# A change to a kernel

A Trainium2 kernel in raw Bass. Each change is traced through the code before it is run; then its result is given, and at the end why.

## The inputs

From the reference program:

~~~python
D_MODEL = 1024
BATCH = 1
SEQ = 256
DEPTH = 2
GRID_W = 64
CTX_LEN = 256
N_MIXERS = 2
N_POOL_GROUPS = 4
POOL_WINDOWS = (2, 4, 8, 16)
POOL_GROUP_DIM = D_MODEL // N_POOL_GROUPS
HEAD_DIM = 128
N_Q_HEADS = D_MODEL // HEAD_DIM
N_KV_HEADS = 2
Q_PER_KV = N_Q_HEADS // N_KV_HEADS
QKV_DIM = (N_Q_HEADS + 2 * N_KV_HEADS) * HEAD_DIM
ROPE_THETA = 10000.0
Q_BLOCK = 128
D_FF = 4 * D_MODEL
N_MOD = 6
EPS = 1e-6
N_POOL_LAYERS = (DEPTH + 1) // 2
N_ATTN_LAYERS = DEPTH // 2
DEPTH_2 = 4
N_MIXERS_2 = 3
HEAD_DIM_2 = 64
PLE_DIM = 256
D_FF_2 = 4 * D_MODEL
NORM_EPS = 1e-6
NEG_INF = -1e30
REL_BUCKETS = 32
REL_MAX_DIST = 128
REL_HEADS = D_MODEL // HEAD_DIM_2
DA_HEADS = D_MODEL // (2 * HEAD_DIM_2)
DA_IN = 3 * D_MODEL
NSA_HEADS = D_MODEL // HEAD_DIM_2
NSA_KV_GROUPS = 4
NSA_GROUP_SIZE = NSA_HEADS // NSA_KV_GROUPS
NSA_CMP_LEN = 32
NSA_CMP_STRIDE = 16
NSA_CMP_HIDDEN = 256
NSA_SEL_LEN = 64
NSA_TOP_N = 16
NSA_WINDOW = 512
NSA_Q_CHUNK = 64
NSA_FORCE_SCORE = 1e4
def setup_inputs(seed=0):
    out = dict(first_inputs(seed))
    for name, value in second_inputs(seed + 1).items():
        if name != "x":
            out[name + "_2"] = value
    return out
def setup_inputs(seed=0):
    import zlib
    import numpy as np
    out = dict(_drawn_inputs(seed))
    spreads = {}
    factors = {'g_q': 8.0, 'g_k': 8.0, 'da_subln_2': 3.255}
    for name, (base, spread) in spreads.items():
        noise = np.random.default_rng([zlib.crc32(name.encode()), seed]).standard_normal(out[name].shape)
        drawn = base * np.exp(spread * noise) if base else spread * noise
        out[name] = __import__('jax').numpy.asarray(drawn.astype(out[name].dtype))
    for name, factor in factors.items():
        out[name] = (out[name] * factor).astype(out[name].dtype)
    return out
~~~

## The kernel

This version passes the check below. Parts that the changes do not touch are left out, as marked.

~~~python
import math
from contextlib import ExitStack
import numpy as np
import concourse.bass as bass
from concourse import mybir
from concourse.alu_op_type import AluOpType as ALU
F32 = mybir.dt.float32
F32R = mybir.dt.float32r
ACT = mybir.ActivationFunctionType
AX = mybir.AxisListType
P = 128
D = 1024
KT = D // P
SEQ = 256
# ... lines 15 to 18 left out
HALF = 64
# ... lines 20 to 31 left out
def shape_constants():
# ... lines 33 to 54 left out
    return {
# ... lines 56 to 64 left out
        "k_swap": np.eye(P, dtype=np.float32)[:, (np.arange(P) + HALF) % P].copy(),
        "k_modsel": np.array([[1, 0], [0, 1], [1, 0], [0, 1], [1, 1]], np.float32),
    }
STEPS = {
# ... lines 69 to 72 left out
    "scalar_preparation": ("cond_tanh", "vector_cols", "square0", "h_rows", "pooled_cols", "diff_hi", "wp_hi", "r_row", "ple_hi", "lam_exp"),
    "scalar_layer1": ("y0_first", "v1_rows", "head_square", "k1_normed", "q1_normed", "k1_cols", "q1_cols"),
    "scalar_sparse": ("shifted", "blk_hi", "gelu_in", "gelu_tanh", "hid_cols", "kc_cols", "gate_cols", "gate_tanh", "nsa_v", "nsa_k_swapped", "cmp_exp", "pc_cols"),
    "scalar_forgetting": ("forget_cols", "forget_steps"),
    "vector_preparation": ("cond_steps", "cond_split", "sel_rows", "wp_lo", "diff_full0", "diff_full1", "bias_rows", "mod_cols", "pre_scale", "gate_gain", "cols_full", "diag_r", "diag", "diff_lo", "ple_lo", "ple_mixed"),
    "vector_layer1": ("rope_scaled", "rotate_swap", "rotate_cos", "rotated", "k1_rotated", "k1_ctx", "q1_rotated", "score1_top", "recip1"),
    "vector_sparse": ("blk_full", "blk_lo", "wg_hi", "wg_split", "gelu", "half_r", "gate_half", "spread_hid", "v_block", "cmp_bias", "cmp_biased", "cmp_max",
# ... lines 80 to 86 stand in the diff
class Ticks:
    def __init__(self, make):
        self.make, self.semaphores, self.count, self.value = make, {}, {}, {}
    def begin(self):
        self.count = {}
    def mark(self, signal, *key, by=1):
        name = SHARED.get(signal, signal)
        if name not in self.semaphores:
            self.semaphores[name] = self.make(name)
        self.count[name] = self.count.get(name, 0) + by
        self.value[(signal,) + key] = (self.semaphores[name], self.count[name])
        return self.semaphores[name], by
    def also(self, event, same):
        self.value[event] = self.value[same]
    def at(self, signal, *key):
        return self.value.get((signal,) + key, (None, 0))
# ... lines 103 to 110 left out
        self.engine, self.passed = engine, {}
    def wait_ge(self, semaphore, value):
        if self.passed.get(semaphore.name, 0) < value:
            self.passed[semaphore.name] = value
            self.engine.wait_ge(semaphore, value)
def view(base, offset, dims):
    return bass.AP(base.tensor, base.offset + offset, [list(base.ap[0])] + [list(d) for d in dims])
# ... lines 118 to 131 left out
def _build(nc, A, out, ctx):
    sb = lambda name, shape, dt=F32: ctx.enter_context(nc.sbuf_tensor(name, shape, dt))
    ticks = Ticks(lambda name: ctx.enter_context(nc.semaphore(name)))
    mark, at = ticks.mark, ticks.at
# ... lines 136 to 147 left out
    ctx_rows, _ = with_twin("ctx_rows", [P, TT, D])
# ... lines 149 to 160 left out
    r_row = sb("r_row", [P, SEQ])
# ... lines 162 to 172 left out
    bank = lambda i: psum[:, i, :]
# ... lines 174 to 251 left out
    minus_half = scalars(32)
# ... lines 253 to 275 left out
    cond_in = view(vector_cols[:, :], 0, [[1, KT], [KT, 2]])
# ... lines 277 to 285 left out
    def y_banks(t):
        return view(bank(2 * t), 0, [[1, D]])
    seqs = [x_rows, ctx_rows]
# ... lines 289 to 302 left out
    slim_both = lambda k, ts: view(slim_h, k * SEQ + ts.start, [[KT * SEQ, 2], [1, ts.stop - ts.start]])
# ... lines 304 to 332 left out
    blocks = lambda a, t: a[:, 0:P] if t == 0 else a[:, P:3 * P]
    mask8 = lambda t: mask_src[:, P:SEQ] if t == 0 else mask_src[:, :]
    spare_e = [square_out[:, a * 384:a * 384 + 384] for a in range(2)]
    p_rows = work[:, 0:512].rearrange("p (t n) -> p t n", t=TT)
    p_split = [twin(work[:, 512 + o:1024 + o].rearrange("p (k n) -> p k n", k=2)) for o in (0, 512)]
    ple_y = ctx_rows
    ple_tanh = lambda i, t, ch: work[:, 8192 * (i == 1) + t * D + ch * 512:8192 * (i == 1) + t * D + ch * 512 + 512]
    LAST_SCORE = [("score", 0, 7, 1), ("score", 1, 15, 1), ("score", 2, 15), ("score", 3, 7, 1)]
    X_BEFORE = ["mlp1", "ple0", "ple1", "ple2"]
# ... lines 342 to 347 stand in the diff
    da_o = work[:, 9216:11264].rearrange("p (t n) -> p t n", t=TT)
    lam_in = work[:, 11264:11520]
    da_sq = work[:, 11264:12288]
    fox_q, fox_k = (work[:, o:o + 4096].rearrange("p (a h n) -> p a h n", a=2, h=KT) for o in (0, 4096))
    empty = lambda par: slice(HALF - par * HALF, P - par * HALF)
    decay_row = lambda par, n: slice(HALF - par * HALF + n, HALF - par * HALF + n + 1)
    fox_v = work[:, 8192:11264].rearrange("p (t g n) -> p t g n", t=TT, g=8)
    fox_e = [work[:, 11264 + a * 384:11648 + a * 384] for a in range(2)] + spare_e
    fox_p = [view(ctx_rows[:, :, :], a * 384, [[1, 384]]) for a in range(4)]
# ... lines 357 to 363 left out
    G, R = 4, 4
    nsa_q = qk_cols[0]
# ... lines 366 to 371 left out
    pc_cols = ctx_rows[:, 0, 512:1024].rearrange("p (m n) -> p m n", m=2)
    v_block = ctx_rows[:, 1, :].rearrange("p (m h d) -> p m h d", m=2, h=8)
# ... lines 374 to 377 left out
    blk_h, blk_l = (ctx_rows[:, t, :].rearrange("p (k n) -> p k n", k=16) for t in range(2))
# ... lines 379 to 383 left out
    by_head = lambda a: view(a, 0, [[NC, 32], [1, NC]])
    m32, s32 = stats2[:, 0:32], stats2[:, 32:64]
    spread = lambda a: view(a, 0, [[1, 32], [0, NC]])
    def tensor_program(e, w):
        freed = [None] * 8
        chunk = [0]
        def mm(out_, lhs, rhs, start, stop):
            return e.matmul(out_, lhs, rhs, start=start, stop=stop, skip_group_check=True)
# ... lines 392 to 395 left out
        def peek(later=0):
            n = chunk[0] + later
            w.wait_ge(*at("chunk_lo", n))
            return n, chunk_parts(n)
        def take():
            got = peek()
            chunk[0] += 1
            return got
        def turn_vectors(part, rows):
            w.wait_ge(*at("at_ident"))
            w.wait_ge(*at("at_vectors", part))
            bank_wait(0)
            e.transpose(bank(0)[:, 0:rows], vector_rows[0:rows, :], ident[0:rows, 0:rows]).then_inc(*mark("vectors_turned", part))
            freed[0] = ("vector_cols", part)
        def half_modulation(layer, m, ch):
            for k_half in range(2):
# ... lines 412 to 414 left out
                for k in range(4):
                    for p, part in enumerate(parts):
                        last = k == 3 and p == 1
                        step = mm(bank(ch)[0:4, :], cond[:, k_half * 4 + k, :], part[:, k, :], k_half == 0 and k == 0 and p == 0, k_half == 1 and last)
                step.then_inc(*mark("chunk_used", n))
            freed[ch] = ("mods_row", layer, m, ch)
        def mod_rows(signal, key, layer, m, slot, which, first_bank):
            for ch in range(2):
# ... lines 423 to 426 left out
                step = mm(bank(first_bank + ch), sel_rows[:, which, :], half(mods[:, slot, :], ch), True, True)
            step.then_inc(*mark(signal, *key))
        def mod_to_cols(layer, m, slot):
# ... lines 430 to 434 left out
            for k in range(KT):
                step = mm(bank(2)[:, 2 * k:2 * k + 2], mods[:, slot, k * P:(k + 1) * P], mod_select[:, :], True, True)
            step.then_inc(*mark("mod_turned", layer, m))
            freed[2] = ("mod_cols", layer, m)
        def to_cols(key, rows, first_bank):
            for b in range(KT // 2):
                bk = first_bank + b
                bank_wait(bk)
                for j in range(2):
                    k = 2 * b + j
                    for t in range(TT):
                        w.wait_ge(*at("diag", key, t))
                        step = mm(bank(bk)[:, (2 * j + t) * P:(2 * j + t + 1) * P], rows[:, t, k * P:(k + 1) * P], diag[:, t, :], True, True)
# ... lines 448 to 459 left out
        def rows_product(cols, n_k, key, ready, first_bank=0, begin=True, end=True, first_k=0, second_tile=None):
# ... lines 461 to 466 left out
            for group in groups:
# ... lines 468 to 489 left out
                else:
                    step.then_inc(*mark("chunk_used", chunks[-1][0]))
# ... lines 492 to 505 left out
        def mlp(key, cols_key):
            for q in range(QUARTERS + 1):
                if q < QUARTERS:
                    for n in range(KT // 2):
# ... lines 510 to 515 left out
                        step.then_inc(*mark("chunk_used", c))
# ... lines 517 to 554 left out
        def layer0_mixer():
# ... lines 556 to 569 left out
            mm(bank(3)[0:16, 0:BIAS_W], rel, onehot, True, True).then_inc(*mark("bias_product"))
# ... lines 571 to 585 left out
        def last_quarter():
            q, taken = QUARTERS - 1, []
            for pair in range(2):
                for ch in range(2):
                    for n in range(2):
# ... lines 591 to 604 left out
                        if pair == 1:
                            if n == 0:
                                step.then_inc(*mark("chunk_used", used))
                            else:
                                ticks.also(("chunk_used", used), ("y0", q, ch, 3))
        def layer0_mlp():
# ... lines 611 to 619 left out
                        hidden_tile(bank(4 + j)[:, ts], parts, [c[:, :, ts] for c in cols], lambda b: ("cols", "mlp0.0", b), j)
            for q in range(QUARTERS):
# ... lines 622 to 628 left out
                        step = hidden_tile(bank(bk)[:, ts], parts, [c[:, :, ts] for c in cols], lambda b: ("cols", "mlp0.1", b), j)
# ... lines 630 to 644 left out
                for ch in range(2):
                    for n in range(2):
                        used, parts = take()
                        for i in range(4):
                            if n == 0:
                                bank_wait(i)
                            for j in range(4):
                                w.wait_ge(*at("hid0", q, 4 * n + j))
                                for m, (lhs, rhs) in enumerate(three([c[:, 4 * n + j, i * P:(i + 1) * P] for c in (f0_h, f0_l)], [c[:, j, :] for c in parts])):
                                    step = mm(bank(i), lhs, rhs, n == 0 and j == 0 and m == 0, n == 1 and j == 3 and m == 2)
# ... lines 655 to 657 left out
                        if n == 0:
                            step.then_inc(*mark("chunk_used", used))
                        else:
                            ticks.also(("chunk_used", used), ("y0", q, ch, 3))
        def project(tiles, banks, chunks, cols_key, signal, *key):
            for i in tiles:
                bk = banks[i]
                bank_wait(bk)
                for c, (_, parts) in enumerate(chunks):
                    for j in range(4):
                        w.wait_ge(*at("cols", cols_key, 2 * c + j // 2))
                        for m, (lhs, rhs) in enumerate(three([h[:, 4 * c + j, i * P:(i + 1) * P] for h in (wide_h, wide_l)], [h[:, j, :] for h in parts])):
                            step = mm(bank(bk), lhs, rhs, c == 0 and j == 0 and m == 0, c == 1 and j == 3 and m == 2)
                step.then_inc(*mark(signal, *key, i))
        def layer1_attention():
            def queries(c):
                chunks = [take(), take()]
                project(range(TT), (Q1_BANK[c], Q1_BANK[c] + 1), chunks, "attn1.0", "q1", c)
                for n, _ in chunks:
                    ticks.also(("chunk_used", n), ("q1", c, 1))
# ... lines 678 to 691 left out
            to_cols("attn1.1", ctx_rows, 0)
# ... lines 693 to 700 left out
            for c, _ in chunks:
                ticks.also(("chunk_used", c), ("kv1", 3))
# ... lines 703 to 711 left out
            def scores(i):
# ... lines 713 to 716 left out
                mm(bank(bk), q1_cols[:, h, t * P:(t + 1) * P], k1_cols[:, h // (HQ // HKV), :], True, True).then_inc(*mark("score1", i))
# ... lines 718 to 726 left out
            def values(i):
# ... lines 728 to 734 left out
                for k in range(AT):
                    step = mm(bank(ok)[:, 0:SEQ], kv_rows[:, k, v * P:(v + 1) * P], p1_cols[:, h % 2, k, :], k == 0, k == AT - 1)
# ... lines 737 to 742 left out
        def columns_product(i, signal, key, cols_key, n, bk=None):
            c, parts = take()
            bk = 4 + n % 4 if bk is None else bk
            bank_wait(bk)
            for j in range(2):
                step = hidden_tile(bank(bk)[:, j * SEQ:(j + 1) * SEQ], parts, (slim_h, slim_l), lambda b: ("cols", cols_key, b), j)
            step.then_inc(*mark("chunk_used", c))
            if (n == 1 and signal == "qk_cols") or (n == 0 and signal == "nsa_natural"):
                for t in range(TT):
                    w.wait_ge(*at("diag_r", i, t))
                    bank_wait(1)
                    step = mm(bank(1)[:, t * P:(t + 1) * P], diag[:, t, :], ident[:, :], True, True)
                    step.then_inc(*mark("r_turned", i, t))
                freed[1] = ("r_row", i)
            freed[bk] = (signal,) + key
        def wide_values(i, cols_key, signal, second_tile):
            for ch in range(2):
                chunks = [take(), take()]
                for t in range(TT):
                    bk = 2 * ch + t
                    bank_wait(bk)
                    for k_half, (_, parts) in enumerate(chunks):
                        for j in range(4):
                            w.wait_ge(*at("cols", cols_key, t, 2 * k_half + j // 2))
                            for m, (lhs, rhs) in enumerate(three([x[:, 4 * k_half + j, t * P:(t + 1) * P] for x in (slim_h, slim_l)], [x[:, j, :] for x in parts])):
                                step = mm(bank(bk), lhs, rhs, k_half == 0 and j == 0 and m == 0, k_half == 1 and j == 3 and m == 2)
# ... lines 769 to 772 left out
                for c, _ in chunks:
                    ticks.also(("chunk_used", c), ("v_product", i, ch, 1))
# ... lines 775 to 778 left out
                for t in range(TT):
                    step = e.transpose(bank(bk)[:, (2 * k + t) * P:(2 * k + t + 1) * P], p_rows[:, t, k * P:(k + 1) * P], ident[:, :])
            step.then_inc(*mark("ple_turned", i))
            freed[bk] = ("ple_lo", i)
        def differential(i, a, cols_key, second_tile):
            wide_values(i, cols_key, "da_v", second_tile)
            for n in range(8):
# ... lines 786 to 796 stand in the diff
                bk = 6 + h % 2
                w.wait_ge(*at("da_mixed", i, h))
                bank_wait(bk)
                for b in range(3):
                    step = e.transpose(bank(bk)[:, b * P:(b + 1) * P], da_e[h % 4][0][:, b * P:(b + 1) * P], ident[:, :])
                step.then_inc(*mark("p_turned", i, h))
                freed[bk] = ("p_cols", i, h)
            def values(h):
                w.wait_ge(*at("p_cols", i, h))
                w.wait_ge(*at("da_v", i, 1, 1))
                for t in range(TT):
                    ob = 2 * t + h // 4
                    bank_wait(ob)
                    for k in range(t + 1):
                        step = mm(bank(ob)[:, (h % 4) * P:(h % 4 + 1) * P], da_cols[h % 2][:, (t + k) * P:(t + k + 1) * P], da_v[:, k, h * P:(h + 1) * P], k == 0, k == t)
# ... lines 812 to 828 left out
            rows_product((slim_h, slim_l), 4, f"mix{i}", lambda n: ("o_lo", i, n), first_bank=4, end=False)
# ... lines 830 to 832 left out
            rows_product((slim_h, slim_l), 4, f"mix{i}", lambda n: ("o_lo", i, 2 + n), first_bank=4, begin=False, first_k=4)
            return 4
        def forgetting(i, cols_key, second_tile):
# ... lines 836 to 839 left out
            for k in range(KT):
                for m, (lhs, rhs) in enumerate(three((fox_wf_h[:, k, :], fox_wf_l[:, k, :]), [c[:, k, :] for c in (slim_h, slim_l)])):
                    step = mm(bank(0)[0:16, 0:SEQ], lhs, rhs, k == 0 and m == 0, k == KT - 1 and m == 2)
            step.then_inc(*mark("forget_product"))
            freed[0] = ("forget_cols",)
            for n in range(3):
                columns_product(i, "qk_cols", (i, n), cols_key, n)
# ... lines 847 to 852 left out
            for n in range(3, 6):
                columns_product(i, "qk_cols", (i, n), cols_key, n)
# ... lines 855 to 857 left out
            for s in range(TT):
                step = mm(bank(0)[0:16, 0:SEQ], fox_z[:, s, :], fox_cum[:, s, :], s == 0, s == 1)
            step.then_inc(*mark("cumulated"))
            freed[0] = ("fox_decay", 1)
            for n in range(6, 8):
                columns_product(i, "qk_cols", (i, n), cols_key, n)
            def scores(h):
                bk = h % 2
                w.wait_ge(*at("qk_cols", i, 7))
                w.wait_ge(*at("at_decay", 3))
                w.wait_ge(*at("pad_ones", 3))
                bank_wait(bk)
                for t in range(TT):
                    step = mm(blocks(bank(bk), t), fox_q[:, h % 2, h // 2, t * P:(t + 1) * P], fox_k[:, h % 2, h // 2, 0:(t + 1) * P], True, True)
# ... lines 872 to 881 left out
            def values(h):
# ... lines 883 to 887 left out
                w.wait_ge(*at("v_zeros", i))
                bank_wait(ob)
                for par in range(2):
                    pc = fox_p[(h - 1 + par) % 4]
                    v = lambda t: fox_v[:, t, j, par * HALF:par * HALF + P]
                    mm(bank(ob)[:, 0:SEQ], v(0), pc[:, 0:SEQ], par == 0, False)
                    step = mm(bank(ob)[:, P:SEQ], v(1), pc[:, SEQ:3 * P], False, par == 1)
# ... lines 895 to 897 left out
            rows_product((slim_h, slim_l), 4, f"mix{i}", lambda n: ("o_lo", i, KT - 1), end=False)
            turn_p(i, 7)
            rows_product((slim_h, slim_l), 4, f"mix{i}", lambda n: ("o_lo", i, KT - 1), begin=False, first_k=4)
            return 0
        def make_v(b, first_bank, cols_key, second_tile=None):
            c, parts = take()
            for t in range(TT):
                bk = first_bank + t
                bank_wait(bk)
                for k in range(KT):
                    w.wait_ge(*at("cols", cols_key, t, k // 2))
                    for m, (lhs, rhs) in enumerate(three([x[:, k, t * P:(t + 1) * P] for x in (slim_h, slim_l)], [x[:, k, :] for x in parts])):
                        step = mm(bank(bk)[:, 0:256], lhs, rhs, k == 0 and m == 0, k == KT - 1 and m == 2)
# ... lines 911 to 914 left out
            ticks.also(("chunk_used", c), ("nsa_v_product", b, 1))
        def sparse(i, cols_key, second_tile):
            make_v(0, 2, cols_key, second_tile)
            for b in range(2):
                columns_product(i, "nsa_natural", (b,), cols_key, b)
            def shift_tokens(b):
# ... lines 921 to 923 left out
                mm(bank(6 + b), swap, natural[b].rearrange("p m n -> p (m n)"), True, True).then_inc(*mark("swapped", b))
                freed[6 + b] = ("shifted", b)
            def make_q(n):
                columns_product(i, "nsa_q", (n,), cols_key, n, bk=2 + n % 2)
            def make_k(b):
                columns_product(i, "nsa_k", (b,), cols_key, b)
            def swap_k(b):
                w.wait_ge(*at("nsa_k", b))
                bank_wait(6 + b)
                mm(bank(6 + b), swap, nsa_k[:, b, 0, :, :].rearrange("p m n -> p (m n)"), True, True).then_inc(*mark("k_swapped", b))
                freed[6 + b] = ("nsa_k_swapped", b)
            def hidden_product(b):
                for c in range(2):
# ... lines 937 to 943 left out
                    step.then_inc(*mark("chunk_used", used))
# ... lines 945 to 988 left out
            for t in range(TT):
                for h in range(16):
                    part, g, bk = slice(HALF * (h % 2), HALF * (h % 2) + HALF), h // R, 6 + h % 2
# ... lines 992 to 1014 left out
            def scores(h):
                part, swapped = slice(HALF * (h % 2), HALF * (h % 2) + HALF), (h + h // R) % 2
# ... lines 1017 to 1100 left out
            rows_product((slim_h, slim_l), KT, f"gate{i}", lambda n, t: ("cols", f"ple{i}", t, n), second_tile=lambda: turn_tile(f"ple{i}", f"mlp{i + 2}", 4, 1))
# ... lines 1102 to 1104 left out
    def scalar_program(e, w):
        chunk, split = [0], [0]
        act = e.activation
        def split_to(n):
            while split[0] <= min(n, len(plan) - 1):
# ... lines 1110 to 1112 left out
                if c >= HI_SLOTS:
                    w.wait_ge(*at("chunk_used", c - HI_SLOTS))
                act(hi[c % HI_SLOTS][:, :], raw[c % RAW_SLOTS][:, :], ACT.Copy).then_inc(*mark("chunk_hi", c))
        def take(later=0):
            n = chunk[0] + later
            split_to(n + ahead(n))
            if not later:
                chunk[0] += 1
            return n
# ... lines 1122 to 1132 left out
        def vector_columns(part, lo, rows):
            w.wait_ge(*at("vectors_turned", part))
            act(vector_cols[:, lo:rows], bank(0)[:, lo:rows], ACT.Copy).then_inc(*mark("vector_cols", part))
        def half_modulation(layer, m, slot, ch, take=take):
            for k_half in range(2):
                n = take()
            w.wait_ge(*at("chunk_used", n))
# ... lines 1140 to 1190 left out
        def mlp(key, before):
            w.wait_ge(*at(*before))
            c0 = chunk[0]
            for q in range(QUARTERS + 1):
                if q < QUARTERS:
                    hh, hl = hidden_parts(q)
                    for n in range(KT // 2):
# ... lines 1198 to 1200 left out
                        w.wait_ge(*at("chunk_used", c))
                        if q >= 2:
                            w.wait_ge(*at("chunk_used", c0 + 11 + 8 * (q - 2)))
# ... lines 1204 to 1210 left out
        def layer0_mixer():
# ... lines 1212 to 1220 left out
            def tokens(n):
                w.wait_ge(*at("root", "stats0", n))
                for t in range(TT):
                    i = 2 * n + t
                    act(h_row(i), (x_rows, ctx_rows)[n][:, t, :], ACT.Copy, scale=stats0[:, i:i + 1]).then_inc(*mark("h_rows", i))
# ... lines 1226 to 1258 left out
            w.wait_ge(*at("wp_scaled"))
# ... lines 1260 to 1322 left out
        def layer1_attention():
# ... lines 1324 to 1329 left out
            def blocks(n):
                w.wait_ge(*at("mod_cols", 1, 0))
                w.wait_ge(*at("pre_scale", 1, 1, 1))
                to_cols_blocks(f"attn1.{n}", mod_cols[:, 1, 1, :, n], mod_cols[:, 1, 0, :, n], wide_h[:, :, n * SEQ:(n + 1) * SEQ], attn_full(n))
# ... lines 1334 to 1340 left out
            def head_scales(src, dst, ss, key, done):
                w.wait_ge(*at("root", key))
# ... lines 1343 to 1420 left out
        def columns_product(i, first):
            take()
            if first:
                w.wait_ge(*at("r_turned", i, 1))
                if i:
                    w.wait_ge(*at(*R_ROW_FREED[i]))
                act(r_row[:, :], bank(1)[:, 0:SEQ], ACT.Copy).then_inc(*mark("r_row", i))
# ... lines 1428 to 1432 left out
        def wide_values(i, signal, dst, src):
            for ch in range(2):
                take()
                take()
                for t in range(TT):
                    w.wait_ge(*at("v_product", i, ch, t))
                    w.wait_ge(*at("root", f"mix{i}"))
# ... lines 1440 to 1446 left out
        def differential(i, a):
# ... lines 1448 to 1461 left out
            def values(h):
# ... lines 1463 to 1465 left out
                if h == 3 or h == 7:
                    part = h // 4
# ... lines 1468 to 1471 left out
                    for t in range(TT):
                        act(da_sq[:, t * 512:t * 512 + 512], bank(2 * t + part), ACT.Square).then_inc(*mark("da_square", i, part, t))
# ... lines 1474 to 1513 left out
        def make_v(i, b, first_bank):
            take()
            for t in range(TT):
                w.wait_ge(*at("nsa_v_product", b, t))
                w.wait_ge(*at("root", f"mix{i}"))
                w.wait_ge(*at("v_zeros", i))
                act(view(nsa_v, (b * TT + t) * G * 192 + HALF, [[192, G], [1, HALF]]), view(bank(first_bank + t), 0, [[HALF, G], [1, HALF]]),
                    ACT.Copy, scale=layer_r[i][:, t:t + 1]).then_inc(*mark("nsa_v", b, t))
        def sparse(i):
# ... lines 1523 to 1541 left out
            def gelu(b):
# ... lines 1543 to 1545 left out
                act(gelu_in[:, :], bank(0)[0:HALF, 0:256], ACT.Copy).then_inc(*mark("gelu_in", b))
# ... lines 1547 to 1666 left out
    def vector_program(e, w):
        chunk, split = [0], [0]
        mult, add, subtract = ALU.mult, ALU.add, ALU.subtract
# ... lines 1670 to 1676 left out
        def take(count=1):
            for _ in range(count):
                n = chunk[0]
                split_to(n + ahead(n))
                chunk[0] += 1
            return n
# ... lines 1683 to 1721 left out
                e.tensor_tensor(l, f, h.bitcast(F32), subtract).then_inc(*mark("cols", key, b))
# ... lines 1723 to 1734 left out
                    e.tensor_tensor(slim_l[:, both, ts], src, slim_h[:, both, ts].bitcast(F32), subtract).then_inc(*mark("cols", key, t, b))
# ... lines 1736 to 1770 left out
        def gate_gain(key, n, slot, first_bank, arrived):
            w.wait_ge(*at("gate_rows", key, n))
            w.wait_ge(*at(*arrived))
            e.tensor_tensor(gains[:, slot, :], view(bank(first_bank), 0, [[1, D]]), gains[:, slot, :], mult).then_inc(*mark("gate_gain", key, n))
        def layer0_mixer():
# ... lines 1776 to 1794 left out
            w.wait_ge(*at("cond_zeros"))
# ... lines 1796 to 1898 left out
        def rotate(rows_t, scr, n_heads, table, key, *ready):
            for r in ready:
                w.wait_ge(*at(*r))
            for t in range(TT):
                heads = rows_t(t)
                part = lambda a, o: view(a, o, [[P, n_heads], [64, 2], [1, 32]])
                tbl = lambda o: view(rope, ((2 * table + 1) * TT + t) * P + o, [[0, n_heads], [64, 2], [1, 32]])
                for o in range(2):
                    e.tensor_tensor(part(scr, t * n_heads * P + 32 * o), part(heads, 32 - 32 * o), tbl(32 * o), mult).then_inc(*mark("rotate_swap", key, t, o))
                whole = view(heads, 0, [[P, n_heads], [1, P]])
                swapped = view(scr, t * n_heads * P, [[P, n_heads], [1, P]])
                cos = view(rope, (2 * table * TT + t) * P, [[0, n_heads], [1, P]])
# ... lines 1911 to 1917 left out
        def layer1_attention():
            n0 = chunk[0]
# ... lines 1920 to 1925 left out
            def low(n):
                ts = slice(n * SEQ, (n + 1) * SEQ)
# ... lines 1928 to 1947 left out
            for i in range(2):
                for t in range(TT):
                    cos, sin, g = rope[:, 2 * i, t, :], rope[:, 2 * i + 1, t, :], gqk[:, i, :]
                    pair = lambda a, o: view(a, o, [[64, 2], [1, 32]])
# ... lines 1952 to 1957 left out
            chunk[0] += 2
            low(1)
            rotate_queries(1)
            chunk[0] += 2
# ... lines 1962 to 1964 left out
            for t in range(TT, AT):
                kc = view(kv_rows, t * 512, [[P, HKV], [1, P]])
                e.tensor_tensor(kc, kc, view(gqk[:, :, :], P, [[0, HKV], [1, P]]), mult).then_inc(*mark("k1_ctx", t))
            chunk[0] += 2
# ... lines 1969 to 1991 left out
        def turn_scales(i):
            w.wait_ge(*at("root", f"mix{i}"))
            w.wait_ge(*at("cols_turned", "mlp1", 3))
            if i:
                w.wait_ge(*at("r_turned", i - 1, 1))
            for t in range(TT):
                e.tensor_copy(diag[:, t, :], layer_r[i][:, t:t + 1].broadcast_to([P, P])).then_inc(*mark("diag_r", i, t))
        def columns_product(i, signal, key, dst, used, first=False):
            take()
            if first:
                turn_scales(i)
            n = chunk[0] - 1
            w.wait_ge(*at("chunk_used", n))
            w.wait_ge(*at("r_row", i))
            bk = used
            e.tensor_tensor(dst, bank(bk).rearrange("p (k n) -> p k n", k=2), view(r_row[:, :], 0, [[0, 2], [1, SEQ]]), mult).then_inc(*mark(signal, *key))
        def wait_free(i):
# ... lines 2009 to 2011 left out
            w.wait_ge(*at("cols", f"mix{i}", 3))
        def biased_max(key, bk, e_out, h_bias, cols):
            w.wait_ge(*at("score", *key))
            w.wait_ge(*at("at_bias8"))
            for t in range(TT):
                step = e.tensor_tensor_reduce(blocks(e_out, t), blocks(bank(bk), t), bias_block(h_bias, t), 1.0, -3e38, add, ALU.max, stats2[:, cols + t:cols + t + 1])
            step.then_inc(*mark("score_max", *key))
            w.wait_ge(*at("score_max", *key))
            ms = stats2[:, cols:cols + TT]
            e.tensor_scalar(ms, ms, -0.125, None, mult).then_inc(*mark("neg_max", *key))
        def scale_blocks(e_out, r, key):
            for t in range(TT):
                step = e.tensor_scalar(blocks(e_out, t), blocks(e_out, t), r[:, t:t + 1], None, mult)
            step.then_inc(*mark("norm", *key))
# ... lines 2026 to 2034 stand in the diff
        def differential(i, a):
            lam_init = 0.8 - 0.6 * math.exp(-0.3 * i)
            lam, sub_g = da_lam[a], da_sub[a]
            take(4)
            projected(i)
            pairs = lambda o: view(lam_in, o, [[P, 2], [1, HALF]])
            w.wait_ge(*at("at_lambda", i))
            e.tensor_tensor(pairs(0), pairs(0), pairs(HALF), mult).then_inc(*mark("lam_steps", i, 0))
# ... lines 2043 to 2050 left out
            def scores(h):
                for c in range(2):
                    if h >= 4 and c == 0:
                        w.wait_ge(*at("p_turned", i, h - 4))
                    if h == 3:
                        w.wait_ge(*at("rms_square", f"mix{i}", 1))
                    biased_max((i, h, c), 4 + c, da_e[h % 4][c], 2 * h + c, (2 * h + c) * TT)
            def mix(h):
# ... lines 2059 to 2067 left out
                for t in range(TT):
                    e.tensor_scalar(blocks(e0, t), blocks(e0, t), r[:, t:t + 1], None, mult).then_inc(*mark("da_scaled", i, h, t))
                    w.wait_ge(*at("da_scaled", i, h, t))
                    step = e.scalar_tensor_tensor(blocks(e0, t), blocks(e1_, t), r[:, 2 + t:3 + t], blocks(e0, t), mult, add)
                step.then_inc(*mark("da_mixed", i, h))
            def sub_norm(part):
                ss = da_squares[a][part]
                w.wait_ge(*at("da_square", i, part, 1))
                e.tensor_reduce(ss, view(da_sq, 0, [[P, 8], [1, P]]), AX.X, add).then_inc(*mark("da_sums", i, part))
                yield
                w.wait_ge(*at("root", f"da{i}.{part}"))
                for t in range(TT):
                    e.tensor_tensor(view(da_o, t * D + part * 512, [[P, 4], [1, P]]), view(bank(2 * t + part), 0, [[P, 4], [1, P]]),
                                    view(ss, 4 * t, [[1, 4], [0, P]]), mult).then_inc(*mark("da_normed", i, part, t))
                yield
            first_part = sub_norm(0)
            def turn_o(b):
                bk = (0, 2, 1, 3)[b]
                both = slice(2 * b, 2 * b + 2)
# ... lines 2087 to 2098 left out
            pipelined(KT, scores, mix, None, None, values)
# ... lines 2100 to 2104 left out
        def forgetting(i):
            def padded_product(n):
                take()
                if n == 0:
                    turn_scales(i)
                dst, m = (fox_q, fox_k)[n // 4], n % 4
                w.wait_ge(*at("chunk_used", chunk[0] - 1))
                w.wait_ge(*at("r_row", i))
                for par in range(2):
                    part = slice(HALF * par, HALF * par + HALF)
                    step = e.tensor_tensor(dst[part, par, 2 * m:2 * m + 2, :], bank(4 + m)[part, :].rearrange("p (k n) -> p k n", k=2),
                                           view(r_row[part, :], 0, [[0, 2], [1, SEQ]]), mult)
                step.then_inc(*mark("qk_cols", i, n))
# ... lines 2118 to 2127 left out
            w.wait_ge(*at("root", f"mix{i}"))
# ... lines 2129 to 2141 left out
            def scores(h):
                e_out = fox_e[h % 4]
                w.wait_ge(*at("score", i, h))
                w.wait_ge(*at("mask"))
                if h >= 4:
                    w.wait_ge(*at("p_turned", i, h - 4))
                if h == 2:
                    w.wait_ge(*at("rms_square", f"mix{i}", 1))
                for t in range(TT):
                    step = e.tensor_tensor_reduce(blocks(e_out, t), blocks(bank(h % 2), t), mask8(t), 1.0, -3e38, add, ALU.max,
# ... lines 2152 to 2169 left out
        def sparse(i):
# ... lines 2171 to 2173 left out
            def window_blocks(b):
                w.wait_ge(*at("blk_zeros", b))
# ... lines 2176 to 2206 left out
            w.wait_ge(*at("root", f"mix{i}"))
# ... lines 2208 to 2216 left out
            w.wait_ge(*at("cmp_bias_zero"))
# ... lines 2218 to 2224 left out
            for par in range(2):
                heads = lambda a: view(a, par * NC, [[256, TT], [2 * NC, 8], [1, NC]])
                e.tensor_tensor(heads(s_cmp), view(bank(6 + par), 0, [[P, TT], [NC, 8], [1, NC]]), heads(bc), add).then_inc(*mark("cmp_biased", par))
# ... lines 2228 to 2257 left out
            def scores(h):
                for b in range(2):
                    if h >= 4:
                        w.wait_ge(*at("p_turned", i, h - 4, 1))
                    if h == 3:
                        w.wait_ge(*at("rms_square", f"mix{i}", 1))
                    biased_max((i, h, b), b, nsa_e[h % 4][b], h, 4 * (h % 4) + 2 * b)
            def normalize(h):
# ... lines 2266 to 2271 left out
                e.tensor_tensor(pairs, pairs, view(g_rows, h * 3 + 1, [[1, 2], [48, TT]]), mult).then_inc(*mark("nsa_gated", h))
# ... lines 2273 to 2327 left out
    def gpsimd_program(e, w):
# ... lines 2329 to 2358 left out
        for i in range(4):
            TAIL_BEFORE[f"mlp{i + 2}"] = f"mix{i}"
            if i:
                TAIL_BEFORE[f"mix{i}"] = f"mlp{i + 1}"
# ... lines 2363 to 2366 left out
        def rms(key, r):
            w.wait_ge(*at("rms_square", key, 1))
            inverse_root(r, D, TT, (key,)).then_inc(*mark("root", key))
        load("at_ctx", (), ctx_rows[:, :, :], A["ctx"][0].rearrange("(t p) d -> p t d", p=P))
        load("at_pool", (), pool_m, A["k_pool"])
        e.memset(cond_pad, 0.0).then_inc(*mark("cond_zeros"))
        e.memset(minus_half, -0.5).then_inc(*mark("minus_half"))
        b_ada(0, 1, 0)
        b_ada(0, 0, 1)
        w.wait_ge(*at("minus_half"))
        for n in range(2):
            for i in (2 * n, 2 * n + 1):
                w.wait_ge(*at("square0", i))
            inverse_root(stats0[:, 2 * n:2 * n + 2], D, 2, ("stats0", n)).then_inc(*mark("root", "stats0", n))
# ... lines 2381 to 2391 left out
        e.tensor_tensor(wp_full, wp_full, view(pool_scale, 0, [[256, 4], [0, 2], [1, 256]]), ALU.mult).then_inc(*mark("wp_scaled"))
# ... lines 2393 to 2395 left out
        load("at_table", (), table_dram.ap(), view(by_dist, P - 1, [[-1, P], [1, SEQ]]))
# ... lines 2397 to 2420 left out
        def head_roots(key, first, n):
            w.wait_ge(*at("head_square", key, n - 1))
            inverse_root(head_ss[:, first:first + n], HD, n, (key,)).then_inc(*mark("root", key))
# ... lines 2424 to 2441 left out
        e.memset(mask_src[:, :], 0.0).then_inc(*mark("mask_zero"))
        w.wait_ge(*at("mask_zero"))
        e.affine_select(out=mask_src[:, :], in_=mask_src[:, :], compare_op=ALU.is_ge, fill=NEG8, base=P, pattern=[[-1, SEQ]], channel_multiplier=1).then_inc(*mark("mask"))
# ... lines 2445 to 2447 left out
        def prepare(i):
            for t in range(TT):
                w.wait_ge(*at("x", "mlp1" if i == 0 else f"mlp{i + 1}", t, 1))
            if i % 3 == 0:
                load("at_lambda", (i,), lam_in, A["da_lambda_2"][i // 3:i // 3 + 1].rearrange("a b c -> a (b c)").broadcast_to([P, 4 * HALF]))
                load("at_subln", (i,), da_sub[i // 3], A["da_subln_2"][i // 3].rearrange("(p a) -> p a", a=1))
            elif i == 1:
# ... lines 2455 to 2459 left out
                for c in range(2):
                    load("at_w2k", (c,), w2k[:, :, c * HALF:(c + 1) * HALF], w2_rows(0))
# ... lines 2462 to 2464 left out
                e.memset(nsa_v[:, :, :, :, :], 0.0).then_inc(*mark("v_zeros", i))
                e.memset(cmp_bias[:, :], NEG8).then_inc(*mark("cmp_bias_zero"))
            else:
# ... lines 2468 to 2470 left out
                for par in range(2):
                    for n, pad in enumerate((fox_q, fox_k)):
                        if par + n:
                            w.wait_ge(*at("pad_zeros", 2 * par + n - 1))
                        e.memset(pad[empty(par), par, :, :], 0.0).then_inc(*mark("pad_zeros", 2 * par + n))
                for par in range(2):
                    for n, pad in enumerate((fox_q, fox_k)):
                        w.wait_ge(*(at("pad_ones", 2 * par + n - 1) if par + n else at("pad_zeros", 3)))
                        rows = slice(empty(par).start, empty(par).start + 2)
                        e.memset(pad[rows, par, :, :], 1.0).then_inc(*mark("pad_ones", 2 * par + n))
        a = 0
        for i in range(4):
            prepare(i)
            for t in range(TT):
                for ch in range(2):
                    w.wait_ge(*at("x", X_BEFORE[i], t, ch))
            row_gain((f"n1_{i}",), 0, A["norm_g_2"][i, 1])
            row_gain((f"n3_{i}",), 1, A["norm_g_2"][i, 3])
            rms(f"mix{i}", layer_r[i])
# ... lines 2490 to 2495 stand in the diff
                    w.wait_ge(*at("da_sums", i, part))
                    inverse_root(da_squares[a][part], P, 8, (f"da{i}.{part}",)).then_inc(*mark("root", f"da{i}.{part}"))
                a += 1
            elif i == 1:
                e.memset(ctx_rows[:, 1, :], 0.0).then_inc(*mark("blk_zeros", 0))
                w.wait_ge(*at("cmp_hidden", 0))
                e.memset(ctx_rows[:, 1, :], 0.0).then_inc(*mark("blk_zeros", 1))
            else:
                w.wait_ge(*at("pad_ones", 3))
                e.memset(fox_v[:, :, :, HALF:P], 0.0).then_inc(*mark("v_zeros", i))
                for par in range(2):
                    for n, pad in enumerate((fox_k, fox_q)):
                        w.wait_ge(*at("fox_decay", n))
                        w.wait_ge(*at("pad_ones", 2 * par + 1 - n))
# ... lines 2510 to 2512 left out
            for t in range(TT):
                tail(f"mix{i}", t)
            rms(f"mlp{i + 2}", mlp_r[i])
            w.wait_ge(*at("root", f"mlp{i + 2}"))
# ... lines 2517 to 2522 left out
    def sync_program(e, w):
        def load_chunk(n):
            if n >= RAW_SLOTS:
                w.wait_ge(*at("chunk_used", n - RAW_SLOTS))
            dst = raw[n % RAW_SLOTS][:, :].rearrange("p (k n) -> p k n", k=plan[n].shape[1])
            e.dma_start(dst, plan[n], allow_slow_non_contiguous=True).then_inc(*mark(f"loaded{n % RAW_SLOTS}", n, by=16))
        def load_vectors(part, first, last):
            for n in range(first, last):
                e.dma_start(vector_rows[n * KT:(n + 1) * KT, :], vectors[n][1].rearrange("(k p) -> k p", p=P)).then_inc(*mark(f"at_vectors{part}", n, by=16))
            ticks.also(("at_vectors", part), (f"at_vectors{part}", last - 1))
# ... lines 2533 to 2571 left out
~~~

## The check

Each version is built for the chip and then run in the instruction-level simulator with its race detector on. The run must end, and the outputs must be finite and agree with the reference within bounds. A version can fail by a data race, a semaphore race, a deadlock, NaN or inf, wrong values, a read of memory that it has not written, or a refusal by the build. The simulator fills memory that was never written with NaN and refuses most reads of bytes that still belong to an earlier tile.

## Change 1, to the kernel above

~~~diff
--- before.py
+++ after.py
@@ -80,7 +80,7 @@
                       "cmp_less_max", "cmp_steps", "cmp_normed", "nsa_natural", "nsa_q", "nsa_k", "nsa_gated"),
     "vector_differential": ("lam_steps", "lam_sums", "lam", "sub_gain", "da_sums", "da_normed", "recip_lam", "da_scaled"),
     "vector_forgetting": ("wf_hi", "wf_split", "forget_z", "log_forget", "fox_decay", "recip"),
-    "pool_preparation": ("cond_zeros", "wp_scaled", "pad_zeros", "pad_ones", "minus_half", "mask_zero", "mask", "v_zeros", "blk_zeros", "cmp_bias_zero"),
+    "pool_preparation": ("cond_zeros", "wp_scaled", "pad_zeros", "q_zeros", "pad_ones", "minus_half", "mask_zero", "mask", "v_zeros", "blk_zeros", "cmp_bias_zero"),
     "pool_root": ("tail_root", "mean", "root", "cols_root", "r_square", "r_fourth", "tail_sum", "tail_scaled", "tail_pow"),
 }
 SHARED = {signal: name for name, signals in STEPS.items() for signal in signals}
@@ -342,6 +342,7 @@
     Y_BEFORE = ["mlp1", "gate0", "gate1", "gate2"]
     SUB_LAYERS = ["da", "nsa", "fox", "da"]
     qk_cols = [work[:, o:o + 2048].rearrange("p (h n) -> p h n", h=KT) for o in (0, 2048)]
+    da_q = [qk_cols[0], ctx_rows[:, :, :].rearrange("p t n -> p (t n)").rearrange("p (h n) -> p h n", h=KT)]
     da_v = work[:, 4096:6144].rearrange("p (t n) -> p t n", t=TT)
     da_e = [[work[:, 6144 + (2 * a + c) * 384:6528 + (2 * a + c) * 384] for c in range(2)] for a in range(3)] + [spare_e]
     da_cols = [work[:, 8448 + a * 384:8832 + a * 384] for a in range(2)]
@@ -786,11 +787,11 @@
                 columns_product(i, "qk_cols", (i, n), cols_key, n)
             def scores(h):
                 w.wait_ge(*at("qk_cols", i, 7))
+                w.wait_ge(*at("q_zeros", i, 1))
                 for c in range(2):
-                    part = slice(HALF * c, HALF * c + HALF)
                     bank_wait(4 + c)
                     for t in range(TT):
-                        step = mm(blocks(bank(4 + c), t), qk_cols[0][part, h, t * P:(t + 1) * P], qk_cols[1][part, h, 0:(t + 1) * P], True, True)
+                        step = mm(blocks(bank(4 + c), t), da_q[c][:, h, t * P:(t + 1) * P], qk_cols[1][:, h, 0:(t + 1) * P], True, True)
                     step.then_inc(*mark("score", i, h, c))
                     freed[4 + c] = ("score_max", i, h, c)
             def turn(h):
@@ -2026,9 +2027,22 @@
         def pair_out(i, j, o_bank):
             w.wait_ge(*at("o_hi", i, j))
             e.tensor_tensor(slim_l[:, j, :], bank(o_bank)[:, 0:SEQ], slim_h[:, j, :].bitcast(F32), subtract).then_inc(*mark("o_lo", i, j))
+        def padded_queries(i, n):
+            take()
+            if n == 0:
+                turn_scales(i)
+            w.wait_ge(*at("chunk_used", chunk[0] - 1))
+            w.wait_ge(*at("r_row", i))
+            for c in range(2):
+                part = slice(HALF * c, HALF * c + HALF)
+                step = e.tensor_tensor(da_q[c][part, 2 * n:2 * n + 2, :], bank(4 + n)[part, :].rearrange("p (k n) -> p k n", k=2),
+                                       view(r_row[part, :], 0, [[0, 2], [1, SEQ]]), mult)
+            step.then_inc(*mark("qk_cols", i, n))
         def projected(i):
-            for n in range(8):
-                columns_product(i, "qk_cols", (i, n), qk_cols[n // 4][:, 2 * (n % 4):2 * (n % 4) + 2, :], 4 + n % 4, n == 0)
+            for n in range(4):
+                padded_queries(i, n)
+            for n in range(4, 8):
+                columns_product(i, "qk_cols", (i, n), qk_cols[1][:, 2 * (n % 4):2 * (n % 4) + 2, :], 4 + n % 4)
         def turn_p(i, bk):
             w.wait_ge(*at("ple_hi", i))
             e.tensor_tensor(p_split[1], bank(bk).rearrange("p (k n) -> p k n", k=2), p_split[0].bitcast(F32), subtract).then_inc(*mark("ple_lo", i))
@@ -2490,6 +2504,9 @@
             w.wait_ge(*at("y", Y_BEFORE[i], 1, 1))
             w.wait_ge(*at("cols", f"mix{i}", 3))
             if i % 3 == 0:
+                for c in range(2):
+                    w.wait_ge(*(at("q_zeros", i, 0) if c else at("root", f"mix{i}")))
+                    e.memset(da_q[c][HALF - HALF * c:P - HALF * c, :, :], 0.0).then_inc(*mark("q_zeros", i, c))
                 for part in range(2):
                     if part:
                         load_p(i)
~~~

### Trace

1. The hunks, in diff order.
- `STEPS`: `q_zeros` joins `pool_preparation`, so it shares that semaphore.
- Views: `da_q[0]` is `qk_cols[0]` (`work[:, 0:2048]`), and `da_q[1]` is all of `ctx_rows` seen as [128, 8, 256].
- Tensor `scores(h)`: a new wait on `q_zeros`. The 64-partition slices become full 128-partition operands. Banks 4 and 5 are unchanged.
- Vector: `padded_queries` is new and reads banks 4 to 7. `projected` uses it for n=0..3 and keeps `columns_product` for n=4..7.
- Pool: two memsets per differential layer (i=0 and i=3), marked `q_zeros`.

2. Shapes. `ctx_rows` is [P, TT, D] with TT=2, so 2048 fp32 per partition. Merging `(t n)` is contiguous, and splitting by h=8 leaves 256. The slice `[part, 2n:2n+2, :]` is [64, 2, 256]. `bank(4+n)[part,:]` is 512 wide and splits into 2 x 256. The r_row view is [64, 2, 256] with step 0. All three agree, and no new memory is allocated.

3. Are all bytes of each padded operand written? For c=0, the vector writes partitions 0:64, and the memset slice `HALF - 0 : P - 0` is 64:128. For c=1, the vector writes 64:128 and the memset covers `0:64`. Each memset covers all 8 heads, and vector trips n=0..3 cover heads 0-1, 2-3, 4-5 and 6-7. Every byte has exactly one writer, and the two engines never overlap. The operand is complete.

4. Arithmetic. Head 5, c=1, t=1: the stationary operand is `da_q[1][:, 5, 128:256]` and the moving one is `qk_cols[1][:, 5, 0:256]`. Partitions 0:64 contribute zero times finite keys, and 64:128 contribute the old product. Keys are written on all 128 partitions by `columns_product`, so no NaN meets a zero. The scores equal the former ones, up to summation order at most.

5. Legality. The vector instruction has one PSUM input, one SBUF input and an SBUF output. For c=1 all three start at partition 64; for c=0 all at 0. The output is fp32. The memsets are in SBUF, as Pool needs, and start at 64 and 0. Both matmul operands start at partition 0 and have K=128. The output is 128 columns for t=0 and 256 for t=1, within one bank: 384 fp32. Legal.

6. Vector to tensor order. `scores` waits for `qk_cols, i, 7`. Only the c=1 instruction of each pair increments. Is the c=0 write covered? The Trainium skill's PSUM page calls the VectorE queue strict FIFO, and six later marked vector instructions and more follow the n=0 pair. The closest case is n=3, whose c=0 write has its own c=1 and four key products behind it before mark 7. The bank is also released only by the c=1 mark, after both reads. Covered.

7. Pool to tensor order. `q_zeros, i, 1` is waited on. The c=1 memset itself waits for `q_zeros, i, 0`, so both have landed when the count is reached. The c=0 memset waits for `root, mix{i}`, issued after all earlier Pool preparation marks. Could the shared count be reached by another mark? All increments of `pool_preparation` come from the Pool program, and the next ones after `q_zeros, 0, 1` are for i=1. At i=0 the previous one is `mask` or earlier, with the root chain between. No foreign increment can meet the wait.

8. Missing tick value? The tensor program reads `at("q_zeros", i, 1)`, marked in another program. `begin` clears only `count` and keeps `value`, and the tensor program already reads `pad_ones` in the same way. The two marks per layer have distinct keys.

9. Deadlock? Pool reaches the memsets after x of `X_BEFORE`, the root, `y` of `Y_BEFORE` and `cols, mix{i}, 3`. All of these precede the mixer's scores: x and y come from the preceding sublayer, and cols feed the projections. None waits for a `score`. `da_sums, i, 0`, which needs values, comes after the memsets. `padded_queries` waits for `r_row`, which needs `r_turned` at tensor n==1 and `diag_r` from `turn_scales`; that call still stands before the first wait of n==0. Tensor n=1 uses bank 5, so it does not need n=0 drained. No cycle.

10. Memset of `work[64:128, 0:2048]` against older users. For i=3 `ple_tanh(2, ...)` lies at 0:2048 and feeds x `ple2`; Pool waits for all four x pieces of `X_BEFORE[3]`. For i=0 the hidden data of mlp1 is past once `y, mlp1, 1, 1` is met. The exact placement of hidden buffers is left out. The later overwriter is `load_p(i)`, into `work[:, 0:512]`, with the split up to 1536. Its waits are not printed, but `LAST_SCORE` names score 7, 1 for both differential layers, and the query bytes lay there before the change as well. The memset precedes it through the score chain.

11. `ctx_rows` is the new tenancy. Who had it before?
- i=0: context rows, read by the tensor engine in `to_cols("attn1.1", ctx_rows, 0)`. The attn1.1 columns feed kv1, attention, mlp1 and then x and cols of mix0. The vector write at n=0 waits for `chunk_used` of a product that reads all cols of mix0; Pool waits for x and cols. Both follow.
- i=3: `ple_y` of layer 2, consumed into x `ple2`. The mix3 columns come from that x in both tiles, so the vector's `chunk_used` wait follows it, and Pool waits for x directly.
- Older `fox_p` data of layer 2 are read by values long before `ple_y` is written.

12. Who overwrites `ctx_rows` while scores read it? In mixers 1 and 2 it holds `blk_h`, `v_block` or `fox_p`, so tails, second tile and gain loads leave it free during a mixer. `ple_y` comes from a product that needs `ple_turned`, which the tensor queue issues after scores in `differential`; matmuls complete in program order. The next layer's `blk_zeros` comes after x `ple0`. The evacuation line of `ple_y` is left out, yet its source is later than score 7. Ordered.

13. Removed lines. `projected` loses four `columns_product` calls, whose waits were `chunk_used` and `r_row`; both stand in `padded_queries`. `take()` is called once for each n, so 8 chunks are still consumed, and bank numbers 4+n and 4+n%4 agree. Key slices remain 0:2, 2:4, 4:6, 6:8.

14. Weighing. No printed line shows a fault. The riskiest access is the `ctx_rows` tenancy at i=3 after `ple_y`; the Pool's wait on `x, X_BEFORE[i], t, ch` and the vector's `chunk_used` wait close it. The remaining risk is an unseen user of `ctx_rows` between mlp1 and mix0. The forecast is a pass.

Verdict before the run: it passes the check (chance of passing: 84 in 100).

### Result

The version passed the check. It also gave the right result on a Trainium2 chip.

## Why change 1 passed

A near version failed with a data race:

~~~text
RaceCondition: Serialization hazard (Pool instruction with Q7 core 4 writing SBUF partitions 64-79 then Pool instruction with Q7 core 0 writing SBUF partitions 64-79): the earlier instruction is Pool instruction #118 and engine Pool is only synchronized with Pool instructions through #117 when the current instruction issues; two Q7 cores both reading, or both writing, the same 16 SBUF partitions at the same time can corrupt data and hang the Pool engine (seen on trn2 hardware). Make the Pool engine wait for the earlier instruction's completion before it issues the current one.
Earlier instruction:
[cut]
~~~

From that version to this one:

~~~diff
--- before.py
+++ after.py
@@ -2506,4 +2506,5 @@
             if i % 3 == 0:
                 for c in range(2):
+                    w.wait_ge(*(at("q_zeros", i, 0) if c else at("root", f"mix{i}")))
                     e.memset(da_q[c][HALF - HALF * c:P - HALF * c, :, :], 0.0).then_inc(*mark("q_zeros", i, c))
                 for part in range(2):
~~~

The easiest break is between neighbouring Pool instructions. Pool's last printed compute step before the new memsets is `rms(f"mix{i}", layer_r[i])`, whose final `inverse_root` step marks `root`. The c=0 memset writes `da_q[0][64:128, :, :]`, so its start partition is 64. Its Q7 core 0 therefore writes partitions 64-79. An instruction on all 128 partitions from start 0 has core 4 there.

The near version lacked only the added wait line. Its message names exactly that pair: core 4 writing 64-79, then core 0 writing 64-79, with Pool synchronized only through #117 while #118 is the earlier one. Likely #118 is the last root step and the current instruction the c=0 memset; the printed part does not name them. The rule comes from the message: Pool must wait for the earlier instruction's completion. The Trainium skill's GPSIMD page adds that consecutive Pool instructions are no barrier between cores.

Here `at("root", f"mix{i}")` supplies the wait for c=0. For c=1, `at("q_zeros", i, 0)` orders the pair, though their partitions differ: 64-127 against 0-63. The next printed Pool compute waits for `da_sums`, which lies behind scores that wait for `q_zeros, i, 1`.

The values hold because zeros and queries fill all 128 partitions of each `da_q`.

The trace in hindsight. Steps 3, 4, 7 and 12 carried the forecast: full operands, equal products, ordered zeros, free `ctx_rows`. The gap is the Pool core hazard. Step 7 quotes both added waits but uses them only for counting and landing, and step 5 calls the memsets legal without looking at which core serves partition 64. The riskiest place chosen in step 14, `ctx_rows` at i=3, is not where the near version broke. Step 6 leans on the VectorE queue being FIFO. Steps 7, 10, 11 and 12 rest partly on left-out lines (Pool lines after `mask`, hidden buffers, `load_p` waits, the `ple_y` write). The pass settles those doubts for the simulator, and the chip run gave the right result.

To carry over. When a Pool instruction starting at another partition is added beside existing Pool work, count the Q7 cores from each operand's start partition; where different cores meet on the same 16 partitions, find the wait on the earlier instruction's completion.
